# A change to a kernel

A Trainium2 kernel in raw Bass. Each change is traced through the code before it is run; then its result is given, and at the end why.

## The inputs

From the reference program:

~~~python
D_MODEL = 1024
BATCH = 1
SEQ = 1024
DEPTH = 2
DEC_BATCH = 8
DEC_SEQ = 1
PAST_LEN = 8192
PAGE_SIZE = 128
N_MIXERS = 2
N_DN_LAYERS = (DEPTH + 1) // 2
N_S5_LAYERS = DEPTH // 2
DN_QK_HEADS = 8
DN_V_HEADS = 16
DN_HEAD_K = 128
DN_HEAD_V = 128
DN_KEY_DIM = DN_QK_HEADS * DN_HEAD_K
DN_VAL_DIM = DN_V_HEADS * DN_HEAD_V
DN_CONV_DIM = 2 * DN_KEY_DIM + DN_VAL_DIM
DN_CONV_W = 4
DN_CHUNK = 64
DN_IN_DIM = DN_CONV_DIM + DN_VAL_DIM + 2 * DN_V_HEADS
S5_GROUP = 16
S5_GROUPS = D_MODEL // S5_GROUP
S5_STATE = 64
FFN_HIDDEN = -(-(8 * D_MODEL) // (3 * 256)) * 256
EPS = 1e-6
kernel_name = 'hybrid_gdn_s5_decoder_step'
~~~

The reference program's inputs, by name, type and shape:

~~~text
x_prompt: float32 [1, 1024, 1024]
x_sample: float32 [8, 1, 1024]
state_dn_ssm: float32 [1, 8, 16, 128, 128]
state_dn_conv: float32 [1, 8, 3, 4096]
state_s5_re: float32 [1, 8, 64, 64]
state_s5_im: float32 [1, 8, 64, 64]
norm_mix_g: float32 [2, 1024]
norm_ffn_g: float32 [2, 1024]
final_norm_g: float32 [1024]
w_dn_in: float32 [1, 1024, 6176]
dn_conv_w: float32 [1, 4, 4096]
dn_a_log: float32 [1, 16]
dn_dt_bias: float32 [1, 16]
dn_norm_g: float32 [1, 128]
w_dn_out: float32 [1, 2048, 1024]
s5_a_re: float32 [1, 64, 64]
s5_a_im: float32 [1, 64, 64]
s5_log_dt: float32 [1, 64]
s5_b_re: float32 [1, 64, 64, 16]
s5_b_im: float32 [1, 64, 64, 16]
s5_c_re: float32 [1, 64, 16, 64]
s5_c_im: float32 [1, 64, 16, 64]
s5_d: float32 [1, 1024]
w_s5_glu: float32 [1, 1024, 2048]
w_ffn_in: float32 [2, 1024, 5632]
w_ffn_out: float32 [2, 2816, 1024]
~~~

## The kernel

This version passes the check below. Parts that the changes do not touch are left out, as marked.

~~~python
import math
from contextlib import ExitStack
import itertools
import numpy as np
import concourse.bass as bass
from concourse import mybir
F32 = mybir.dt.float32
F32R = mybir.dt.float32r
ALU = mybir.AluOpType
AF = mybir.ActivationFunctionType
P = 128
D = 1024
KT = D // P
T = 1024
B = 8
N = T + B
NC3 = 3
NB = N // NC3
# ... lines 19 to 22 left out
UW = KT * P
# ... lines 24 to 28 left out
NBLK = T // STEP
G16 = 16
NPAIR = 32
PQ = 4
SR = NPAIR // PQ
XC = NBLK + 1 + B
UC = XC + B
# ... lines 36 to 38 left out
def build(nc, dr, plan):
    ctx = ExitStack()
    with ctx:
# ... lines 42 to 47 left out
        hhi = sb("hhi", [P, KT, N], F32R, hc)
        hlo = sb("hlo", [P, KT, N], F32R, hc)
# ... lines 50 to 53 left out
        whi = sb("whi", [P, 2, UW], F32R)
        wlo = sb("wlo", [P, 2, UW], F32R)
# ... lines 56 to 58 left out
        ps = ctx.enter_context(nc.psum_tensor("ps", [P, 8, 512], F32))
# ... lines 60 to 90 left out
        sems = {"PE": sem("pe_steps"), "ACT": sem("act_steps"), "DVE": sem("dve_steps"), "POOL": sem("pool_steps")}
        class Eng:
# ... lines 93 to 97 left out
            def go(self, ins, *names):
                ins.then_inc(sems[self.who], 1)
                self.n += 1
                for name in names:
                    if name is not None:
                        plan[(self.who, self.pfx + name)] = self.n
                return ins
# ... lines 105 to 108 left out
            def after(self, who, name):
                value = plan.get((who, self.pfx + name))
                if value is None:
                    plan["missing"].add((who, self.pfx + name))
                    value = 1
                self.until(who, value)
# ... lines 115 to 121 left out
            def mark(self):
                self.do(nc.scalar.activation(eps_t[:, 1:2], eps_t[:, 0:1], AF.Copy), "marked")
            def end(self):
                plan[(self.who, self.pfx + "end")] = self.n
            def bank(self, name):
                b = plan.get(("bank", self.pfx + name))
                if b is None:
                    plan["missing"].add(("bank", self.pfx + name))
                    b = 0
                return b
            def meet(self):
                for who in sems:
                    value = plan.get((who, self.pfx + "end"), 0)
# ... lines 135 to 138 left out
        for ph, per, cnt in (("prolog", 1, 1), ("mix", UNITS_MIX, HQK), ("ffn0", UNITS_FFN, FT // 2),
                             ("glu", UNITS_GLU, KT), ("ffn1", UNITS_FFN, FT // 2)):
# ... lines 141 to 159 left out
        stream += list(range(unit_base["glu"][0], unit_base["ffn1"][0])) + ffn_units("ffn1")
        place = {u: k for k, u in enumerate(stream)}
        glu0 = place[unit_base["glu"][0]]
        assert sorted(stream) == list(range(N_UNITS))
        def blk(n):
            return slice(n * NB, (n + 1) * NB)
        def unit(ph, i, u):
            base, per = unit_base[ph]
            return base + i * per + u
        def wait_weights(p, u):
            p.e.wait_ge(w_split, place[u] + 1)
            return place[u] % 2
        def project(p, u, bank, name, ready=None):
            s = wait_weights(p, u)
            for n in range(NC3):
                if ready is not None:
                    ready(n)
                out = ps[:, bank(n), 0:NB]
                k = 0
                for kt in range(KT):
                    w_h = whi[:, s, kt * P:(kt + 1) * P]
                    w_l = wlo[:, s, kt * P:(kt + 1) * P]
                    for w, r in ((w_h, hhi), (w_h, hlo), (w_l, hhi)):
                        ins = nc.tensor.matmul(out, w, r[:, kt, blk(n)], start=k == 0, stop=k == 3 * KT - 1)
                        k += 1
                p.go(ins, f"{name}{n}")
            plan[("PE", f"unit{u}")] = p.n
        def project_pair(p, units, banks, names, ready):
            at = [wait_weights(p, u) for u in units]
            for n in range(NC3):
                ready(n)
                for u, s, bank, name in zip(units, at, banks, names):
                    out = ps[:, bank(n), 0:NB]
                    k = 0
                    for kt in range(KT):
                        w_h = whi[:, s, kt * P:(kt + 1) * P]
                        w_l = wlo[:, s, kt * P:(kt + 1) * P]
                        for w, r in ((w_h, hhi), (w_h, hlo), (w_l, hhi)):
                            ins = nc.tensor.matmul(out, w, r[:, kt, blk(n)], start=k == 0, stop=k == 3 * KT - 1)
                            k += 1
                    p.go(ins, f"{name}{n}")
                    plan[("PE", f"unit{u}")] = p.n
        def project_out(p, u, half, rhi, rlo, bank):
            s = wait_weights(p, u)
            for mm in range(4):
                m = 4 * half + mm
                for n in range(NC3):
                    out = ps[:, bank(m, n), 0:NB]
                    k = 0
                    for kt in range(2):
                        c = kt * 512 + mm * P
                        for w, r in ((whi, rhi), (whi, rlo), (wlo, rhi)):
                            ins = nc.tensor.matmul(out, w[:, s, c:c + P], r[:, kt, blk(n)], start=k == 0, stop=k == 5)
                            k += 1
                    p.go(ins, f"out{m}.{n}")
            plan[("PE", f"unit{u}")] = p.n
        def add_out(v):
            for m in range(KT):
                for n in range(NC3):
                    v.after("PE", f"out{m}.{n}")
                    v.do(nc.vector.tensor_tensor(x[:, m, blk(n)], ps[:, 3 * (m % 2) + n, 0:NB], x[:, m, blk(n)], ALU.add), f"x{m}.{n}")
        LOGEXP = "natural_log_exp_and_others"
        RING = 6
        def ring(buf, k):
            return buf[:, :, :].rearrange("p a n -> p (a n)")[:, k % RING * NB:(k % RING + 1) * NB]
        def square_by(n, kt, last=False):
# ... lines 226 to 228 left out
        def sums(p, n, bank, last=False):
            w = "f" if last else ""
            b = bank("ACT", w + f"ln{n}")
            for kt in range(KT):
                p.after(square_by(n, kt, last), w + f"sq{n}.{kt}")
                p.go(nc.tensor.matmul(ps[:, b, 0:NB], ones[:, :], ring(nsq, KT * n + kt), start=kt == 0, stop=kt == KT - 1), w + f"ss{n}.{kt}")
        def square(e, n, kt, ready=None, last=False):
# ... lines 236 to 241 left out
            if e.who == "ACT":
                e.go(nc.scalar.activation(ring(nsq, k), x[:, kt, blk(n)], AF.Square), w + f"sq{n}.{kt}")
            else:
                e.go(nc.vector.tensor_tensor(ring(nsq, k), x[:, kt, blk(n)], x[:, kt, blk(n)], ALU.mult), w + f"sq{n}.{kt}")
        def root(a, n, last=False):
            w = "f" if last else ""
            a.after("PE", w + f"ss{n}.{KT - 1}")
            a.do(nc.scalar.activation(nr[:, blk(n)], ps[:, a.bank(w + f"ln{n}"), 0:NB], AF.Ln, bias=eps_t[:, 0:1], scale=1.0 / D), w + f"ln{n}")
            a.do(nc.scalar.activation(nr[:, blk(n)], nr[:, blk(n)], AF.Exp, scale=-0.5), w + f"rms{n}")
        def norm_blocks_act(a, ready=None):
            nc.scalar.preload_act_table_set(LOGEXP)
            mine = [(n, kt) for n in range(NC3) for kt in range(KT) if square_by(n, kt) == "ACT"]
            ahead = [s for s in mine if KT * s[0] + s[1] < KT + RING]
            rest = mine[len(ahead):]
            for n, kt in ahead:
                square(a, n, kt, ready)
            for n in range(NC3):
                root(a, n)
                for kt in range(KT):
                    a.after("DVE", f"h{n}.{kt}")
                    a.go(nc.scalar.activation(hhi[:, kt, blk(n)], ring(nh, KT * n + kt), AF.Copy), f"hi{n}.{kt}")
                    if rest and (n == 0 or kt < 2):
                        square(a, *rest.pop(0), ready)
        def norm_blocks_dve(v, gi, ready=None):
# ... lines 266 to 271 left out
            for k in range(NC3 * KT + 2):
                n, kt = divmod(k, KT)
                if n < NC3:
                    if k >= RING:
                        v.after("DVE", f"lo{(k - RING) // KT}.{(k - RING) % KT}")
                    v.after("ACT", f"rms{n}")
                    v.go(V.scalar_tensor_tensor(ring(nh, k), x[:, kt, blk(n)], gains[:, gi, kt:kt + 1], nr[:, blk(n)], ALU.mult, ALU.mult), f"h{n}.{kt}")
                if k >= 2:
                    n, kt = divmod(k - 2, KT)
                    v.after("ACT", f"hi{n}.{kt}")
                    v.go(V.tensor_tensor(hlo[:, kt, blk(n)], ring(nh, k - 2), hhi[:, kt, blk(n)].bitcast(F32), ALU.subtract), f"lo{n}.{kt}")
        def normed(p, n):
            p.after("DVE", f"lo{n}.{KT - 1}")
# ... lines 285 to 337 left out
        def pro_pe(p):
            p.e.wait_ge(const_ready, 1)
            def low_bank(who, name):
                plan[("bank", p.pfx + name)] = int(name[-1])
# ... lines 342 to 344 left out
            project(p, unit("prolog", 0, 0), lambda n: 3 + n, "ba", lambda n: normed(p, n))
# ... lines 346 to 352 left out
            p.go(nc.tensor.matmul(ps[:, 1, 0:128], bst[:, 6, 256:384], upin[:, :], start=True, stop=True), "row")
# ... lines 354 to 357 left out
        def pro_act(a):
            a.e.wait_ge(const_ready, 1)
            norm_blocks_act(a, lambda n, kt: a.e.wait_ge(in_x[n], 16) if kt == 0 or (n, kt) == (1, 4) else None)
            for n in range(NC3):
                a.after("PE", f"ba{n}")
                a.do(nc.scalar.activation(ba[:, blk(n)], ps[:, 3 + n, 0:NB], AF.Copy), "ba")
# ... lines 364 to 371 left out
            a.go(nc.scalar.activation(bst[:, 6, 0:128], ps[:, 1, 0:128], AF.Copy))
# ... lines 373 to 380 left out
        def pro_dve(v):
# ... lines 382 to 403 left out
            flat = lambda a_: a_.rearrange("p c h -> p (c h)")
# ... lines 405 to 474 left out
        def zone(a_):
            return slice(Z * a_, Z * a_ + Z)
        def of_p(r=slice(0, P)):
            return ps[r, LP, 0:4 * Z].rearrange("p (j n) -> p j n", n=Z)
        def of_ty(r=slice(0, P)):
# ... lines 480 to 484 left out
        def f4(a_):
            return a_.rearrange("p a b -> p (a b)")
        def gate_cols(q):
            return slice(QCH * CH * q, QCH * CH * (q + 1)) if q < NQ else slice(T, N)
        def gate_buf(w):
            return gsq[:, :, 0:w] if w > B else gsq[:, :, QCH * CH:]
        def chunk(q, c):
            return slice((QCH * q + c) * CH, (QCH * q + c + 1) * CH)
# ... lines 493 to 499 left out
        def mix_pe(p):
# ... lines 501 to 503 left out
            def use(b, who, name):
# ... lines 505 to 507 left out
                plan[("bank", p.pfx + name)] = b
                return b
            def take(who, name):
                nonlocal dense
                dense += 1
                b = DENSE[(dense - 1) % 7]
                if b in free:
                    free[b] = base + dense / 100
                return use(b, who, name)
# ... lines 517 to 520 left out
            def dense_steps(i, t):
                u = unit("mix", i, t)
                s = wait_weights(p, u)
                for n in range(NC3):
                    b = take("ACT", f"{i}.cv{t}.{n}" if t < 4 else f"{i}.z{t - 4}.{n}")
                    k = 0
                    for kt in range(KT):
                        w_h = whi[:, s, kt * P:(kt + 1) * P]
                        w_l = wlo[:, s, kt * P:(kt + 1) * P]
                        for w, r in ((w_h, hhi), (w_h, hlo), (w_l, hhi)):
                            ins = nc.tensor.matmul(ps[:, b, 0:NB], w, r[:, kt, blk(n)], start=k == 0, stop=k == 3 * KT - 1)
# ... lines 532 to 535 left out
                    if n == NC3 - 1:
                        plan[("PE", f"unit{u}")] = p.n
                    yield
            def gate(g, w, bank=take):
# ... lines 540 to 542 left out
            def norm(i, j):
                p.after("DVE", f"{i}.sq{j}")
                for n in range(NC3):
                    b = take("ACT", f"{i}.ln{j}.{n}")
                    p.go(nc.tensor.matmul(ps[:, b, 0:NB], ones[:, :], sqr[j][:, blk(n)], start=True, stop=True), f"{i}.nk{j}.{n}")
# ... lines 548 to 598 left out
            def out_piece(e, m, n, bank):
                u = unit("mix", e, 6 + m // 4)
# ... lines 601 to 604 left out
                for kt in range(2):
                    c = kt * 512 + (m % 4) * P
                    for w, r in ((whi, ohi), (whi, olo), (wlo, ohi)):
                        ins = nc.tensor.matmul(ps[:, b, 0:NB], w[:, s, c:c + P], r[:, kt, blk(n)], start=k == 0, stop=k == 5)
                        k += 1
                p.go(ins, f"{e}.out{m}.{n}")
                if n == NC3 - 1:
                    plan[("PE", f"unit{u}")] = p.n
# ... lines 613 to 705 left out
            for i in range(HQK):
                e = i - 1
                dense, base = (0 if i else 2), i * NQ * SLOTS - 1
                for k, _ in enumerate(dense_steps(i, 0)):
# ... lines 710 to 713 left out
                for k, _ in enumerate(dense_steps(i, 1)):
# ... lines 715 to 726 left out
                gram(i, 0, take)
# ... lines 728 to 738 left out
            for k in range(8):
                chain(e, NQ - 1, k)
                out_piece(e, k, 0, take)
            gate(f"{e}.{NQ - 1}.", QCH * CH)
            for n in (1, 2):
                for m in range(KT):
                    out_piece(e, m, n, take)
        def mix_act(a):
            A = nc.scalar
            def evac(i, t):
# ... lines 749 to 753 left out
                for n in range(NC3):
                    a.after("PE", g + f"c{t}.{n}")
                    src = ps[:, a.bank(g + f"cv{t}.{n}"), 0:NB]
                    a.go(A.activation(pre[:, t % 2, 3 + n * NB:3 + (n + 1) * NB], src, AF.Copy), g + f"pre{t}")
                    a.go(A.activation(qkv[:, t, blk(n)], src, AF.Copy, scale=cw[:, i, t, 3:4]), g + f"cv{t}.{n}", g + f"cv{t}")
# ... lines 759 to 761 left out
            def root(i, j):
                g = f"{i}."
                for n in range(NC3):
                    a.after("PE", g + f"nk{j}.{n}")
                    a.go(A.activation(sqr[j][:, blk(n)], ps[:, a.bank(g + f"ln{j}.{n}"), 0:NB], AF.Ln, bias=eps_t[:, 0:1]), g + f"ln{j}.{n}")
# ... lines 767 to 772 left out
            def gate_hi(g, cols, free):
# ... lines 774 to 776 left out
                a.go(A.activation(ohi[:, :, cols], qkv[:, 2:4, cols], AF.Copy), g + "ohi")
# ... lines 778 to 781 left out
            def spread_t(i, q):
                g = f"{i}.{q}."
                a.after("DVE", g + "TY4")
                for z in range(2):
                    a.go(A.activation(TOP[zone(z), :, zone(z)], TY[q % 2][zone(z), :, 0:Z], AF.Copy), g + "TOP")
            def spread_y(i, q, zones):
                for z in zones:
                    a.go(A.activation(YY[q % 2][zone(z), :, zone(z)], TY[q % 2][zone(z), :, Z:2 * Z], AF.Copy), f"{i}.{q}.YD")
            def fifth(i, q):
                g = f"{i}.{q}."
                a.after("PE", g + "PY5")
                a.go(A.activation(TOP[zone(1), :, 0:Z], of_ty(zone(1))[:, :, 0:Z], AF.Copy), g + "T5")
                for z in (2, 0):
                    a.go(A.activation(YY[q % 2][zone(z), :, zone(z + 1)], of_ty(zone(z))[:, :, Z:2 * Z], AF.Copy), g + "Y5")
            def chain(i, q, k):
# ... lines 797 to 799 left out
                if k % 4 == 1:
# ... lines 801 to 803 left out
                    for h in range(2):
                        a.go(A.activation(vnew[:, h], ps[:, CB, 256 + h * P:256 + (h + 1) * P], AF.Copy, scale=tg[:, 0, h, cc:cc + 1]), g + f"vn{c}")
                elif k % 4 == 2:
                    a.after("PE", g + f"o{c}")
                    a.go(A.activation(qkv[:, 2:4, chunk(q, c)], ps[:, CB, 0:256].rearrange("p (h n) -> p h n", h=2), AF.Copy), g + f"o{c}")
            def slot(i, q, s):
# ... lines 810 to 825 left out
                if s == 8 and h is not None:
# ... lines 827 to 830 left out
                    a.go(A.activation(drt, ps[0:B, a.bank(f"{i}.drow{h}"), 0:P], AF.Copy), f"{i}.drow{h}")
# ... lines 832 to 836 left out
                if s == 11:
                    a.after("PE", g + "vT")
                    a.go(A.activation(f4(VB), ps[:, a.bank(g + "vb"), :], AF.Copy), g + "vb")
# ... lines 840 to 853 left out
            for i in range(HQK):
# ... lines 855 to 886 left out
                for t in range(2):
                    for n in range(NC3):
                        a.after("PE", g + f"c{4 + t}.{n}")
                        a.go(A.activation(zb[:, t, blk(n)], ps[:, a.bank(g + f"z{t}.{n}"), 0:NB], AF.Silu), g + f"z{t}.{n}")
                A.preload_act_table_set(LOGEXP)
                for q in range(NQ):
                    gq = f"{i}.{q}."
                    for l in range(1, 7):
                        slot(i, q, 2 * (l - 1))
                        a.after("PE", gq + f"P{l}")
                        if l < 6:
                            if l > 1:
                                a.after("PE", gq + f"PY{l - 1}")
                            a.go(A.activation(PP, of_p(), AF.Copy), gq + f"P{l}")
                        else:
                            a.go(A.activation(PP6[H:P], ps[H:P, LP, 0:4 * H].rearrange("p (j n) -> p j n", n=H), AF.Copy), gq + "P6")
# ... lines 903 to 917 left out
        def mix_dve(v):
# ... lines 919 to 1036 left out
            def add_x(e, m, n):
                v.after("PE", f"{e}.out{m}.{n}")
                v.go(V.tensor_tensor(x[:, m, blk(n)], ps[:, v.bank(f"{e}.x{m}.{n}"), 0:NB], x[:, m, blk(n)], ALU.add), f"{e}.x{m}.{n}")
# ... lines 1040 to 1177 left out
        def rotation(p):
            held = [None] * 8
            turn = 0
            def take(who, name):
                nonlocal turn
                b = turn % 8
                if held[b] is not None:
                    p.after(*held[b])
                held[b] = (who, name)
                plan[("bank", p.pfx + name)] = b
                turn += 1
                return b
            return take
        def ffn_pe(ph):
            def body(p):
                take = rotation(p)
                sums(p, 0, take)
                sums(p, 1, take)
                def block_ready(n):
                    if n == 1:
                        sums(p, 2, take)
                    normed(p, n)
                for f in range(NF + 1):
                    if f < NF:
                        if f == 0:
                            project_pair(p, (unit(ph, 0, 0), unit(ph, 0, 1)), (lambda n: take("ACT", f"sg0.0.{n}"), lambda n: take("DVE", f"ab0.0.{n}")), ("g0.0.", "u0.0."), block_ready)
                        for j in range(1 if f == 0 else 0, 2):
                            project(p, unit(ph, f, 2 * j), lambda n: take("ACT", f"sg{f}.{j}.{n}"), f"g{f}.{j}.")
                            if ph == "ffn0" and j == 0 and 0 <= f - 3 < SR:
                                table_pe(p, f - 3, take)
                            project(p, unit(ph, f, 2 * j + 1), lambda n: take("DVE", f"ab{f}.{j}.{n}"), f"u{f}.{j}.")
                    if f >= 1:
                        e = f - 1
                        p.after("DVE", f"alo{e}.1.{NC3 - 1}")
                        def piece(m, n):
                            s = wait_weights(p, unit(ph, e, 4 + m // 4))
                            out = ps[:, take("DVE", f"x{e}.{m}.{n}"), 0:NB]
                            q = 0
                            for kt in range(2):
                                c = kt * 512 + m % 4 * P
                                for w, r in ((whi, ahi), (whi, alo), (wlo, ahi)):
                                    ins = nc.tensor.matmul(out, w[:, s, c:c + P], r[:, e % 2, kt, blk(n)], start=q == 0, stop=q == 5)
                                    q += 1
                            p.go(ins, f"out{e}.{m}.{n}")
                            if n == NC3 - 1:
                                plan[("PE", f"unit{unit(ph, e, 4 + m // 4)}")] = p.n
                        if f == NF:
                            for n in range(NC3):
                                for m in range(KT):
                                    piece(m, n)
                                if n:
                                    sums(p, n - 1, take, True)
                            sums(p, NC3 - 1, take, True)
# ... lines 1231 to 1235 left out
        def store_y(a, n, k0, k1):
            a.after("DVE", f"y{n}.{k1 - 1}")
            nc.scalar.dma_start(dr["y"][:, k0:k1, blk(n)], x[:, k0:k1, blk(n)]).then_inc(out_y, 16)
        def ffn_act(ph):
            def body(a):
                norm_blocks_act(a)
                for f in range(NF + 1):
                    if ph == "ffn0":
                        table_act_start(a, f)
                    if f < NF:
                        if f >= 2:
                            a.after("PE", f"out{f - 2}.{KT - 1}.{NC3 - 1}")
                        for j in range(2):
                            for n in range(NC3):
                                a.after("PE", f"g{f}.{j}.{n}")
                                if f >= 1:
                                    a.after("DVE", f"ab{f - 1}.{j}.{n}")
                                a.go(nc.scalar.activation(sg[:, j, blk(n)], ps[:, a.bank(f"sg{f}.{j}.{n}"), 0:NB], AF.Silu), f"sg{f}.{j}.{n}")
# ... lines 1254 to 1258 left out
                            for n in range(NC3):
                                a.after("DVE", f"ab{f}.{j}.{n}")
                                a.go(nc.scalar.activation(ahi[:, f % 2, j, blk(n)], ab[:, j, blk(n)], AF.Copy), f"ahi{f}.{j}.{n}")
# ... lines 1262 to 1284 left out
        def ffn_dve(ph):
            def body(v):
                V = nc.vector
                norm_blocks_dve(v, 1 if ph == "ffn0" else 3)
                def low(f, j, n):
                    v.after("ACT", f"ahi{f}.{j}.{n}")
                    v.go(V.tensor_tensor(alo[:, f % 2, j, blk(n)], ab[:, j, blk(n)], ahi[:, f % 2, j, blk(n)].bitcast(F32), ALU.subtract), f"alo{f}.{j}.{n}")
# ... lines 1292 to 1294 left out
                for f in range(NF + 1):
                    if f < NF:
# ... lines 1297 to 1303 left out
                        for j in range(2):
                            for n in range(NC3):
                                v.after("PE", f"u{f}.{j}.{n}")
                                v.after("ACT", f"sg{f}.{j}.{n}")
                                v.go(V.tensor_tensor(ab[:, j, blk(n)], ps[:, v.bank(f"ab{f}.{j}.{n}"), 0:NB], sg[:, j, blk(n)], ALU.mult), f"ab{f}.{j}.{n}")
# ... lines 1309 to 1318 left out
                    if f >= 1:
                        e = f - 1
                        ends = f == NF
                        for m, n in ([(m, n) for n in range(NC3) for m in range(KT)] if ends else [(m, n) for m in range(KT) for n in range(NC3)]):
                            v.after("PE", f"out{e}.{m}.{n}")
                            v.go(V.tensor_tensor(x[:, m, blk(n)], ps[:, v.bank(f"x{e}.{m}.{n}"), 0:NB], x[:, m, blk(n)], ALU.add), f"x{e}.{m}.{n}")
# ... lines 1325 to 1327 left out
                if ph == "ffn1":
                    for n in range(NC3):
                        v.after("ACT", f"frms{n}")
                        for kt in range(KT):
                            v.after("DVE", f"x{NF - 1}.{kt}.{n}")
                            v.go(V.scalar_tensor_tensor(x[:, kt, blk(n)], x[:, kt, blk(n)], gains[:, 4, kt:kt + 1], nr[:, blk(n)], ALU.mult, ALU.mult), f"y{n}.{kt}")
# ... lines 1334 to 1336 left out
        ab = sb("ab", [P, 2, N])
        n_sq, n_r, n_h = sg, sb("n_r", [P, N]), ab
        rf = {"sg": sg, "ab": ab}
# ... lines 1340 to 1362 left out
        TCP, TWT = 2 * PQ * 9 * G16, 2 * PQ * P
        TABW = TCP + TWT + 2 * PQ * P
# ... lines 1365 to 1367 left out
        uu = [s_(f"uu{k}", [P, 2 * PQ, UC]) for k in range(3)]
        xp = [s_(f"xp{k}", [P, 2, PQ, XC]) for k in range(2)]
        ee0 = s_("ee0", [P, 2, PQ, NBLK])
        vv = s_("vv", [P, 2, PQ, UC])
# ... lines 1372 to 1375 left out
        yg = s_("yg", [P, 2 * PQ, XC])
        s5c.close()
        EEW, HSW = 2 * PQ * NBLK, STEP * UC
# ... lines 1379 to 1382 left out
        wtl = [t_[:, 0:TWT].rearrange("p (a q n) -> p a q n", a=2, q=PQ) for t_ in tabs5]
        cpl = [t_[:, TWT:TWT + TCP].rearrange("p (a q k c) -> p a q k c", a=2, q=PQ, c=G16) for t_ in tabs5]
        htl = [t_[:, TCP + TWT:TABW].rearrange("p (g n) -> p g n", n=P) for t_ in tabs5]
        yl = ab[:, :, :].rearrange("p a n -> p (a n)")[:, 0:STEP * XC]
        yl3 = yl.rearrange("p (j n) -> p j n", n=XC)
# ... lines 1388 to 1391 left out
        keep_u = nc.dram_tensor("keep_u", (SR, P, STEP, UC), F32, kind="Internal").ap()
        keep_y = nc.dram_tensor("keep_y", (SR, P, STEP, XC), F32, kind="Internal").ap()
        keep_ht = keep_tab[:, :, TCP + TWT:TABW].rearrange("r (c j) (q g n) -> r j g c q n", j=STEP, g=2, n=P)
        KP = (STEP - 1) * G16
        def rnd(a_, r):
            return a_[..., r * PQ:(r + 1) * PQ]
        def table_dve(v, f):
            V = nc.vector
            C1, C2, C3 = 6.28125, 0.0019350051879882812, 2 * math.pi - 6.28125 - 0.0019350051879882812
            if f == 0:
                for dst, shift in ((3, 0.0), (4, math.pi / 2)):
                    yield v.spend(190, V.tensor_scalar(R(5), R(2), 1.0 / (2 * math.pi), shift / (2 * math.pi), ALU.mult, ALU.add))
# ... lines 1404 to 1408 left out
                    yield v.spend(190, V.tensor_scalar(R(6), R(6), shift, math.pi * (1 - 1e-7), ALU.add, ALU.min))
                    yield v.spend(190, V.tensor_scalar(R(dst), R(6), -math.pi * (1 - 1e-7), None, ALU.max), "red")
# ... lines 1411 to 1474 left out
            if 0 <= r < SR:
# ... lines 1476 to 1488 left out
                for g2 in range(2):
                    h = slice(64 * g2, 64 * g2 + 64)
                    yield v.spend(224, V.tensor_copy(bbd[h, :, :, G16 * g2:G16 * g2 + G16], bbq[h]))
                c4 = [cq[:, c].unsqueeze(2).to_broadcast([P, PQ, 9, G16]) for c in range(2)]
                l4 = [rnd(lam[:, c], r).rearrange("p k q -> p q k").unsqueeze(3).to_broadcast([P, PQ, 9, G16]) for c in range(2)]
                fl = lambda a_: a_.rearrange("p q k c -> p (q k c)")
# ... lines 1495 to 1526 left out
        def table_pe(p, r, take):
            p.after("DVE", f"bp{r}")
            for c in range(2):
                b = take("ACT", f"wt{r}.{c}")
                for pi in range(PQ):
                    ins = nc.tensor.transpose(ps[:, b, pi * P:(pi + 1) * P], bp[:, c, pi].rearrange("p a b -> p (a b)"), ident[:, :])
                p.go(ins, f"wt{r}.{c}")
            b = take("ACT", f"kk{r}")
            for pi in range(PQ):
                for c in range(2):
                    ins = nc.tensor.matmul(ps[0:32, b, pi * P:(pi + 1) * P], bbd[:, c, pi], cp[:, c, pi, 0:STEP].rearrange("p a b -> p (a b)"), start=c == 0, stop=c == 1)
            p.go(ins, f"K{r}")
        def table_act_start(a, f):
            A = nc.scalar
            r = f - 4
            if 0 <= r < SR:
                a.after("DVE", f"dd{r}")
                for j in range(STEP):
                    for g2 in range(2):
                        A.dma_start(keep_ht[r, j, g2], kk[G16 * g2:G16 * g2 + G16, :, KP - G16 * j:KP - G16 * j + P]).then_inc(kk_kept, 16)
# ... lines 1547 to 1552 left out
        def table_act_drain(a, r):
# ... lines 1554 to 1559 left out
            for c in range(2):
                a.after("PE", f"wt{r}.{c}")
                a.go(A.activation(wt[:, c].rearrange("p a b -> p (a b)"), ps[:, a.bank(f"wt{r}.{c}"), :], AF.Copy), f"wt{r}.{c}")
            a.after("PE", f"K{r}")
            a.do(A.activation(kk[:, :, KP:KP + P], ps[0:32, a.bank(f"kk{r}"), :].rearrange("p (q n) -> p q n", n=P), AF.Copy), f"kk{r}")
# ... lines 1565 to 1567 left out
        def s5_tables(s, r):
            sp = s.e
            if r >= 4:
                s.after("PE", f"y{r - 2}.1")
                s.after("DVE", f"xp{r - 2}")
# ... lines 1573 to 1588 left out
        def s5_sync(s, more_weights):
            sp = s.e
            s.begin("s5", 0)
            def inputs(r):
# ... lines 1593 to 1595 left out
                sp.dma_start(uu[r % 3][:, :, :], keep_u[r].rearrange("(g c) j n -> (c j) g n", c=G16)).then_inc(uu_in[r], 16)
            def samples(r):
                if r >= 2:
                    s.after("PE", f"y{r - 2}.1")
                    s.after("DVE", f"xp{r - 2}")
                    s.after("POOL", f"sto{r - 2}")
                sp.dma_start(xp[r % 2][:, :, :, NBLK + 1:XC], dr["s5i"][r]).then_inc(xp_in[r], 16)
# ... lines 1603 to 1605 left out
            for who in ("PE", "ACT", "DVE"):
                s.until(who, plan.get((who, "ffn00.end"), 1))
# ... lines 1608 to 1616 left out
            s.after("POOL", "zero")
# ... lines 1618 to 1624 left out
            for r in range(SR):
# ... lines 1626 to 1631 left out
                s.after("ACT", f"ge{r}")
                for j in range(STEP):
                    sp.dma_start(keep_y[r].rearrange("(g c) j n -> j c g n", c=G16)[j], yg[G16 * j:G16 * (j + 1), :, :]).then_inc(y_store, 16)
# ... lines 1635 to 1638 left out
                s.after("POOL", f"sto{r}")
                sp.dma_start(dr["s5o"][r], sto[r % 2][:, :, :, :]).then_inc(s5_out[r % 2], 16)
                if r:
                    s.after("ACT", f"hi{r - 1}")
                    s.after("POOL", f"lo{r - 1}")
                sp.wait_ge(y_store, 16 * STEP * (r + 1))
                sp.dma_start(yl, keep_y[r].rearrange("p j n -> p (j n)")).then_inc(y_in, 16)
        def s5_pool(g):
            G = nc.gpsimd
            g.begin("s5", 0)
            for who in ("PE", "ACT", "DVE"):
                g.until(who, plan.get((who, "ffn00.end"), 1))
# ... lines 1651 to 1653 left out
            g.e.wait_ge(kk_kept, 32 * STEP * SR)
            for o in range(2):
                g.go(G.memset(xp[o][:, :, :, 0], 0.0), "zero")
            for r in range(SR):
                o = r % 2
                lr, li = (rnd(lam[:, c, 1], r).unsqueeze(2).to_broadcast([P, PQ, B]) for c in range(2))
                sr, si = xp[o][:, 0, :, NBLK + 1:XC], xp[o][:, 1, :, NBLK + 1:XC]
                g.after("ACT", f"vv{r}")
                g.e.wait_ge(xp_in[r], 16)
                if r >= 2:
                    g.e.wait_ge(s5_out[o], 16 * (r // 2))
                for c, (m0, m1, o_) in enumerate(((sr, si, ALU.subtract), (si, sr, ALU.add))):
                    g.do(G.tensor_tensor(sml[:, 0], m0, lr, ALU.mult))
                    g.do(G.tensor_tensor(sml[:, 1], m1, li, ALU.mult))
                    g.do(G.tensor_tensor(sml[:, 0], sml[:, 0], sml[:, 1], o_))
                    g.do(G.tensor_tensor(sto[o][:, c, :, 1:1 + B], sml[:, 0], vv[:, c, :, XC:UC], ALU.add), f"smp{r}")
                g.after("DVE", f"xp{r}")
                for c in range(2):
                    g.do(G.tensor_copy(sto[o][:, c, :, 0], xp[o][:, c, :, NBLK]), f"sto{r}")
                if r:
                    g.after("ACT", f"hi{r - 1}")
                    low_y(g, G, r - 1)
            g.end()
        def low_y(e, E, r):
            yt = yl3[:, :, 0:NBLK].rearrange("p j c -> p c j")
            lt = hlo[:, r, 0:T].rearrange("p (c j) -> p c j", j=STEP)
            ht_ = hhi[:, r, 0:T].bitcast(F32).rearrange("p (c j) -> p c j", j=STEP)
            e.go(E.tensor_tensor(lt, yt, ht_, ALU.subtract))
            e.do(E.tensor_tensor(hlo[:, r, T:N], yl3[:, 0, NBLK + 1:XC], hhi[:, r, T:N].bitcast(F32), ALU.subtract), f"lo{r}")
        def s5_dve(v):
            V = nc.vector
            for k in range(2):
                v.go(V.memset(hs[k][:, :, NBLK:UC], 0.0), "hz")
            def scaled(kt):
                if kt >= 2:
                    v.e.wait_ge(u_store[kt - 2], 16)
                else:
                    v.after("DVE", "hz")
                ho = hs[kt % 2]
                i0 = x[:, kt, 0:T].rearrange("p (c j) -> p c j", j=STEP)
                i1 = n_r[:, 0:T].rearrange("p (c j) -> p c j", j=STEP)
                v.go(V.scalar_tensor_tensor(ho[:, :, 0:NBLK].rearrange("p j c -> p c j"), i0, gains[:, 2, kt:kt + 1], i1, ALU.mult, ALU.mult))
                v.go(V.scalar_tensor_tensor(ho[:, 0, NBLK + 1:XC], x[:, kt, T:N], gains[:, 2, kt:kt + 1], n_r[:, T:N], ALU.mult, ALU.mult))
                v.go(V.scalar_tensor_tensor(ho[:, STEP - 1, XC:UC], x[:, kt, T:N], gains[:, 2, kt:kt + 1], n_r[:, T:N], ALU.mult, ALU.mult), f"hs{kt}")
            for kt in range(5):
                scaled(kt)
            for r in range(SR):
                o = r % 2
                v.after("ACT", f"vv{r}")
                v.e.wait_ge(tab_in[r], 32)
                vr, vi = vv[:, 0, :, 0:NBLK], vv[:, 1, :, 0:NBLK]
                er, ei = ees5[r][:, 0], ees5[r][:, 1]
                v.go(V.tensor_tensor(r1[:, 0], vr, er, ALU.mult))
                v.go(V.tensor_tensor(r2[:, 0], vi, ei, ALU.mult), f"m{r}.0")
                v.go(V.tensor_tensor(r1[:, 1], vi, er, ALU.mult))
                v.go(V.tensor_tensor(r2[:, 1], vr, ei, ALU.mult), f"m{r}.1")
                v.after("DVE", f"m{r}.0")
                v.go(V.tensor_tensor(r1[:, 0], r1[:, 0], r2[:, 0], ALU.add), f"s{r}.0")
                v.after("DVE", f"m{r}.1")
                v.go(V.tensor_tensor(r1[:, 1], r1[:, 1], r2[:, 1], ALU.subtract), f"s{r}.1")
                for c in range(2):
                    v.after("DVE", f"s{r}.{c}")
                    for pi in range(PQ):
                        m8 = R(19)[:, r * PQ + pi:r * PQ + pi + 1].to_broadcast([P, NBLK])
                        v.go(V.tensor_tensor_scan(r1[:, c, pi], m8, r1[:, c, pi], 0.0, ALU.mult, ALU.add), f"scan{r}.{c}")
                if r >= 2:
                    v.after("PE", f"y{r - 2}.1")
                    v.after("POOL", f"sto{r - 2}")
                xr, xi = xp[o][:, 0, :, 1:NBLK + 1], xp[o][:, 1, :, 1:NBLK + 1]
                v.after("DVE", f"scan{r}.0")
                v.go(V.tensor_tensor(xr, r1[:, 0], er, ALU.mult))
                v.go(V.tensor_tensor(r2[:, 1], r1[:, 0], ei, ALU.mult), f"b{r}.0")
                v.after("DVE", f"scan{r}.1")
                v.go(V.tensor_tensor(xi, r1[:, 1], er, ALU.mult))
                v.go(V.tensor_tensor(r2[:, 0], r1[:, 1], ei, ALU.mult), f"b{r}.1")
                v.after("DVE", f"b{r}.1")
                v.go(V.tensor_tensor(xi, xi, r2[:, 1], ALU.add))
                v.go(V.tensor_tensor(xr, xr, r2[:, 0], ALU.subtract), f"xp{r}")
                for kt in ((5, 6), (7,))[r] if r < 2 else ():
                    scaled(kt)
# ... lines 1734 to 1739 stand in the diff
                p.e.wait_ge(uu_in[r], 16)
                if r:
                    p.after("ACT", f"vv{r - 1}")
                for c in range(2):
# ... lines 1744 to 1750 stand in the diff
                p.e.wait_ge(tab_in[r], 32)
                p.e.wait_ge(xp_in[r], 16)
# ... lines 1753 to 1773 stand in the diff
                o = r % 2
                if r:
                    a.after("DVE", f"s{r - 1}.1")
# ... lines 1777 to 1793 stand in the diff
                a.go(A.activation(hhi[:, r, 0:T].rearrange("p (c j) -> p c j", j=STEP), yt, AF.Copy))
                a.do(A.activation(hhi[:, r, T:N], yl3[:, 0, NBLK + 1:XC], AF.Copy), f"hi{r}")
            inner(0)
            for r in range(SR):
                if r + 1 < SR:
                    inner(r + 1)
                outer(r)
                if r:
                    high(r - 1)
# ... lines 1803 to 1809 stand in the diff
                if free[b] is not None:
                    p.after(*free[b])
# ... lines 1812 to 1822 stand in the diff
                    if m >= 1:
                        a.after("DVE", f"ab{m - 1}.{n}")
                    a.go(nc.scalar.activation(rf["sg"][:, 0, blk(n)], ps[:, k % 8, 0:NB], AF.Sigmoid), f"sig{m}.{n}")
                    k += 1
# ... lines 1827 to 1833 stand in the diff
                    if m >= 1:
                        v.after("DVE", f"x{m - 1}.{n}")
                    v.go(V.tensor_tensor(rf["ab"][:, 0, blk(n)], ps[:, k % 8, 0:NB], rf["sg"][:, 0, blk(n)], ALU.mult), f"ab{m}.{n}")
                    k += 1
                k += 3
                for n in range(NC3):
                    v.after("DVE", f"ab{m}.{n}")
                    v.go(V.tensor_tensor(x[:, m, blk(n)], x[:, m, blk(n)], rf["ab"][:, 0, blk(n)], ALU.add), f"x{m}.{n}")
        PH = [("prolog", 1), ("mix", 1), ("ffn0", 1), ("s5", 1), ("glu", 1), ("ffn1", 1)]
        nothing = lambda e: None
        base_nrm = (nsq, nr, nh)
        block = ctx.enter_context(nc.Block())
        def program(who, eng, table):
            nonlocal nsq, nr, nh
            E = Eng(who, eng)
            for ph, cnt in PH:
                if ph == "prolog":
                    nsq, nr, nh = base_nrm
                else:
                    nsq, nr, nh = n_sq, n_r, n_h
                for i in range(cnt):
                    E.begin(ph, i)
                    table[ph](E)
                    E.end()
                    E.meet()
        @block.sync
        def _(sp):
            for k, (dst, src) in enumerate(((gains, "gains"), (alog, "alog"), (cw, "cw"), (ng, "ng"), (par, "par"))):
                sp.dma_start(dst[tuple([slice(None)] * len(dst.shape))], dr[src]).then_inc(in_par, 16)
            sp.dma_start(dskip[:, :, :], dr["d"].rearrange("(q m) k -> m k q", m=32), allow_slow_non_contiguous=True).then_inc(in_par, 16)
            for n in range(NC3):
                sp.dma_start(x[:, :, blk(n)], dr["x"][:, :, blk(n)]).then_inc(in_x[n], 16)
            def weights(k0, k1):
                for k in range(k0, k1):
                    if k >= 2:
                        sp.wait_ge(w_split, k - 1)
                    sp.dma_start(wraw[:, k % 2, :], dr["w"][stream[k]]).then_inc(w_loaded[k % 2], 16)
            E = Eng("SP", sp)
            E.begin("mix", 0)
            done = 0
            for i in range(HQK + 1):
                k = 4 if i == 0 else place[unit("mix", 0, 5)] + 5 if i == 1 else place[unit("mix", i - 2, 7)] + 3
                weights(done, k)
                done = k
                mix_rows(E, i)
            weights(done, glu0)
            S = Eng("SP", sp)
            s5_early(S)
            weights(glu0, glu0 + 2)
            s5_sync(S, lambda: weights(glu0 + 2, glu0 + 4))
            weights(glu0 + 4, N_UNITS)
        @block.gpsimd
        def _(pool):
            G = nc.gpsimd
            G.memset(ones[:, :], 1.0)
            G.memset(wtick[:, :], 0.0)
            G.memset(eps_t[:, 0:1], EPS).then_inc(const_ready, 1)
            G.memset(incl[:, :], 3.0e38)
            G.memset(wide, 1.0).then_inc(const_ready, 1)
            pool.wait_ge(const_ready, 2)
            def select(out, in_, pattern, base, cm, op=ALU.is_ge, fill=0.0):
                return G.affine_select(out=out, in_=in_, compare_op=op, fill=fill, base=base, pattern=pattern, channel_multiplier=cm)
            select(ident[:, :], ones[:, :], [[-1, P]], 0, 1, ALU.is_equal)
            select(upin[:, :], ones[:, :], [[1, P]], 0, -1)
            select(incl[:, :], incl[:, :], [[1, P]], 0, -1, fill=-30000.0)
            select(slow[:, :], ones[:, :], [[-1, P]], -1, 1).then_inc(const_ready, 1)
            for l in range(LV):
                m = wide[:, l].rearrange("p (a t b) -> p a t b", t=2, b=1 << l)
                G.memset(m[:, :, 0, :], 0.0).then_inc(const_ready, 1) if l == 0 else G.memset(m[:, :, 0, :], 0.0).then_inc(lev_done, 1)
            pool.wait_ge(const_ready, 4)
            pool.wait_ge(lev_done, LV - 1)
            for l in range(LV):
                s = 1 << l
                m = wide[:, l].rearrange("p (a t b) -> p a t b", t=2, b=s)[:, :, 1, :]
                select(m, m, [[-2 * s, P // (2 * s)], [0, s]], 0, 1).then_inc(lev_done, 1)
                pool.wait_ge(lev_done, LV - 1 + 2 * l + 1)
                select(m, m, [[2 * s, P // (2 * s)], [0, s]], s - 1, -1).then_inc(lev_done, 1)
            pool.wait_ge(lev_done, 3 * LV - 1)
            done = 3 * LV - 1
            for z in range(4):
# ... lines 1914 to 1925 left out
            def split(k0, k1):
                for k in range(k0, k1):
                    slot = k % 2
                    pool.wait_ge(w_loaded[slot], 16 * (k // 2 + 1))
                    if k >= 2:
                        pool.wait_ge(sems["PE"], plan.get(("PE", f"unit{stream[k - 2]}"), 1))
                    G.tensor_tensor(wtick[:, 1:2], wtick[:, 0:1], wtick[:, 0:1], ALU.add)
                    G.tensor_copy(whi[:, slot, :], wraw[:, slot, :]).then_inc(w_hi, 1)
                    pool.wait_ge(w_hi, k + 1)
                    G.tensor_tensor(wlo[:, slot, :], wraw[:, slot, :], whi[:, slot, :].bitcast(F32), ALU.subtract).then_inc(w_split, 1)
            split(0, glu0 + 2)
            s5_pool(Eng("POOL", pool))
            split(glu0 + 2, N_UNITS)
        act_t = {"prolog": pro_act, "mix": mix_act, "ffn0": ffn_act("ffn0"), "s5": s5_act, "glu": glu_act, "ffn1": ffn_act("ffn1")}
        dve_t = {"prolog": pro_dve, "mix": mix_dve, "ffn0": ffn_dve("ffn0"), "s5": s5_dve, "glu": glu_dve, "ffn1": ffn_dve("ffn1")}
        pe_t = {"prolog": pro_pe, "mix": mix_pe, "ffn0": ffn_pe("ffn0"), "s5": s5_pe, "glu": glu_pe, "ffn1": ffn_pe("ffn1")}
# ... lines 1942 to 1959 left out
def program(nc, plan):
    ins, outs = _shapes()
# ... lines 1962 to 1964 left out
    build(nc, dr, plan)
def kernel(**inp):
    import concourse.bacc as _bacc
    from concourse.bass_utils import run_bass_kernel_spmd as _run
    I = {k: np.asarray(v) for k, v in inp.items()}
    A = {}
# ... lines 1971 to 2020 left out
    plan = {}
    for _ in range(2):
        plan["missing"] = set()
        nc = _bacc.Bacc("TRN2", target_bir_lowering=False, num_devices=1)
        program(nc, plan)
    assert not plan["missing"], plan["missing"]
# ... lines 2027 to 2046 left out
~~~

## The check

Each version is built for the chip and then run in the instruction-level simulator with its race detector on. The run must end, and the outputs must be finite and agree with the reference within bounds. A version can fail by a data race, a semaphore race, a deadlock, NaN or inf, wrong values, a read of memory that it has not written, or a refusal by the build. The simulator fills memory that was never written with NaN and refuses most reads of bytes that still belong to an earlier tile.

## Change 1, to the kernel above

~~~diff
--- before.py
+++ after.py
@@ -1734,6 +1734,8 @@
                 v.after("DVE", f"xp{r}")
             v.after("ACT", f"hi{SR - 1}")
             low_y(v, V, SR - 1)
+        def glu_bank(j, n):
+            return (3 * j + n + 6) % 8
         def s5_pe(p):
             def inner(r):
                 p.e.wait_ge(wt_in[r], 16)
@@ -1744,7 +1746,8 @@
                     for pi in range(PQ):
                         for g2 in range(2):
                             h = slice(64 * g2, 64 * g2 + 64)
-                            ins = nc.tensor.matmul(ps[h, 2 * c + pi // 3, (pi % 3) * UC:(pi % 3 + 1) * UC], wtl[r][:, c, pi, h], uu[r % 3][:, 2 * pi + g2, :], start=True, stop=True)
+                            b, k = (c, pi) if pi < 3 else (2, c)
+                            ins = nc.tensor.matmul(ps[h, b, k * UC:(k + 1) * UC], wtl[r][:, c, pi, h], uu[r % 3][:, 2 * pi + g2, :], start=True, stop=True)
                     p.go(ins, f"vv{r}.{c}")
             def outer(r):
                 o = r % 2
@@ -1753,21 +1756,49 @@
                 p.after("DVE", f"xp{r}")
                 if r:
                     p.after("ACT", f"ge{r - 1}")
-                acc = lambda g2, pi: ps[:, 4 + 2 * g2 + pi // 3, (pi % 3) * XC:(pi % 3 + 1) * XC]
-                for pi in range(PQ):
+                acc = lambda g2, pi: ps[:, 3 + g2, pi * XC:(pi + 1) * XC] if pi < 3 else ps[:, 5, g2 * XC:(g2 + 1) * XC]
+                def state(pi, c, g2):
+                    h = slice(64 * g2, 64 * g2 + 64)
+                    nc.tensor.matmul(acc(g2, pi), cpl[r][h, c, pi, 1:9].rearrange("p k c -> p (k c)"), xp[o][h, c, pi, :], start=c == 0, stop=False)
+                def lags(pi, g2):
+                    g = 2 * pi + g2
+                    p.go(nc.tensor.matmul(acc(g2, pi), htl[r][:, g, :], uu[r % 3][:, g, 0:XC], start=False, stop=True), f"y{r}.{g2}", f"z{r}" if pi == 3 else None)
+                for pi in range(3):
                     for c in range(2):
                         for g2 in range(2):
-                            h = slice(64 * g2, 64 * g2 + 64)
-                            nc.tensor.matmul(acc(g2, pi), cpl[r][h, c, pi, 1:9].rearrange("p k c -> p (k c)"), xp[o][h, c, pi, :], start=c == 0, stop=False)
+                            state(pi, c, g2)
                     for g2 in range(2):
-                        g = 2 * pi + g2
-                        ins = nc.tensor.matmul(acc(g2, pi), htl[r][:, g, :], uu[r % 3][:, g, 0:XC], start=False, stop=True)
-                        p.go(ins, f"y{r}.{g2}")
+                        lags(pi, g2)
+                for g2 in range(2):
+                    for c in range(2):
+                        state(3, c, g2)
+                    lags(3, g2)
+            def ahead(j, n, kts):
+                s = wait_weights(p, unit("glu", 0, j))
+                for kt in kts:
+                    p.after("ACT", f"hi{kt}")
+                    p.after("POOL", f"lo{kt}")
+                    w_h = whi[:, s, kt * P:(kt + 1) * P]
+                    w_l = wlo[:, s, kt * P:(kt + 1) * P]
+                    for q, (w, a_) in enumerate(((w_h, hhi), (w_h, hlo), (w_l, hhi))):
+                        ins = nc.tensor.matmul(ps[:, glu_bank(j, n), 0:NB], w, a_[:, kt, blk(n)], start=kt == 0 and q == 0, stop=False)
+                p.go(ins, f"ahead{j}.{n}")
             inner(0)
             for r in range(SR):
                 if r + 1 < SR:
                     inner(r + 1)
                 outer(r)
+                if r >= 2:
+                    for n in range(2):
+                        ahead(0, n, (r - 2,))
+            for n in range(2):
+                ahead(0, n, (KT - 2,))
+            p.after("ACT", f"vv{SR - 1}")
+            ahead(0, 2, range(KT - 1))
+            for n in range(2):
+                ahead(1, n, range(KT - 1))
+            p.after("ACT", f"ge{SR - 1}")
+            ahead(1, 2, range(KT - 1))
         def s5_act(a):
             A = nc.scalar
             def inner(r):
@@ -1777,17 +1808,16 @@
                     a.after("POOL", f"smp{r - 1}")
                 for c in range(2):
                     a.after("PE", f"vv{r}.{c}")
-                    for p0, p1 in ((0, 3), (3, PQ)):
-                        a.go(A.activation(vv[:, c, p0:p1], ps[:, 2 * c + p0 // 3, 0:(p1 - p0) * UC].rearrange("p (a b) -> p a b", b=UC), AF.Copy), f"vv{r}")
+                    a.go(A.activation(vv[:, c, 0:3], ps[:, c, 0:3 * UC].rearrange("p (a b) -> p a b", b=UC), AF.Copy), f"vv{r}")
+                a.go(A.activation(vv[:, :, 3], ps[:, 2, 0:2 * UC].rearrange("p (a b) -> p a b", b=UC), AF.Copy), f"vv{r}")
             def outer(r):
                 if r:
                     a.e.wait_ge(y_store, 16 * STEP * r)
+                d4 = yg[:, :, :].rearrange("p (q g) n -> p q g n", g=2)
+                a.after("PE", f"z{r}")
                 for g2 in range(2):
-                    a.after("PE", f"y{r}.{g2}")
-                    for p0, p1 in ((0, 3), (3, PQ)):
-                        y3 = ps[:, 4 + 2 * g2 + p0 // 3, 0:(p1 - p0) * XC].rearrange("p (a b) -> p a b", b=XC)
-                        d3 = yg[:, :, :].rearrange("p (q g) n -> p q g n", g=2)[:, p0:p1, g2]
-                        a.go(A.activation(d3, y3, AF.Gelu_apprx_tanh), f"ge{r}")
+                    a.go(A.activation(d4[:, 0:3, g2], ps[:, 3 + g2, 0:3 * XC].rearrange("p (a b) -> p a b", b=XC), AF.Gelu_apprx_tanh), f"ge{r}")
+                a.go(A.activation(yg[:, 6:8], ps[:, 5, 0:2 * XC].rearrange("p (a b) -> p a b", b=XC), AF.Gelu_apprx_tanh), f"ge{r}")
             def high(r):
                 a.e.wait_ge(y_in, 16 * (r + 1))
                 yt = yl3[:, :, 0:NBLK].rearrange("p j c -> p c j")
@@ -1803,7 +1833,7 @@
             high(SR - 1)
         def glu_pe(p):
             free = [None] * 8
-            k = 0
+            k = 6
             def take(drain):
                 nonlocal k
                 b = k % 8
@@ -1812,11 +1842,22 @@
                 free[b] = drain
                 k += 1
                 return b
-            for m in range(KT):
+            kt = KT - 1
+            for j, (name, drain) in enumerate((("a", ("DVE", "ab")), ("b", ("ACT", "sig")))):
+                s = wait_weights(p, unit("glu", 0, j))
+                for n in range(NC3):
+                    out = ps[:, take((drain[0], f"{drain[1]}0.{n}")), 0:NB]
+                    w_h = whi[:, s, kt * P:(kt + 1) * P]
+                    w_l = wlo[:, s, kt * P:(kt + 1) * P]
+                    for q, (w, a_) in enumerate(((w_h, hhi), (w_h, hlo), (w_l, hhi))):
+                        ins = nc.tensor.matmul(out, w, a_[:, kt, blk(n)], start=False, stop=q == 2)
+                    p.go(ins, f"{name}0.{n}")
+                plan[("PE", f"unit{unit('glu', 0, j)}")] = p.n
+            for m in range(1, KT):
                 project(p, unit("glu", m, 0), lambda n: take(("DVE", f"ab{m}.{n}")), f"a{m}.")
                 project(p, unit("glu", m, 1), lambda n: take(("ACT", f"sig{m}.{n}")), f"b{m}.")
         def glu_act(a):
-            k = 3
+            k = 9
             for m in range(KT):
                 for n in range(NC3):
                     a.after("PE", f"b{m}.{n}")
@@ -1827,7 +1868,7 @@
                 k += 3
         def glu_dve(v):
             V = nc.vector
-            k = 0
+            k = 6
             for m in range(KT):
                 for n in range(NC3):
                     v.after("ACT", f"sig{m}.{n}")
~~~

### Trace

1. Hunks in order.
- `glu_bank(j, n)`: `(3j+n+6)%8`, so j=0 gives banks 6, 7, 0 and j=1 gives 1, 2, 3.
- s5_pe inner: pi<3 goes to bank c, pi=3 to bank 2 at column c*UC.
- s5_pe outer: pi<3 goes to bank 3+g2, pi=3 to bank 5 at column g2*XC; new name `z{r}`; new `state`, `lags`.
- `ahead` in s5_pe: partial GLU sums for kt 0..6 into the glu banks, reading whi, wlo, hhi, hlo.
- s5_act inner and outer: drains regrouped to banks 0, 1, 2 and 3, 4, 5.
- glu_pe: k=6, m=0 does only kt=7 with start=False. glu_act k=9, glu_dve k=6.

2. Sizes. `STEP` is hidden, but yg is stored in STEP pieces of G16=16 partitions, so STEP=8, NBLK=128, XC=137, UC=145, NB=344. Three UC are 435 columns, three XC 411, two UC 290, two XC 274, and NB is 344. All are within 512 fp32, one bank.

3. Inner, bank 2. Does c=1 disturb c=0? The outputs are `ps[h, 2, 0:145]` and `ps[h, 2, 145:290]`, each `start=True, stop=True`. The PSUM page of the Trainium skill says a first matmul clears bits over bank × quadrants, not data. Nothing accumulates here, so c=0's values remain. ACT reads bank 0 after `vv{r}.0` while PE may be in banks 1 and 2. It reads bank 1 after `vv{r}.1`, and bank 2 afterwards on the same queue, behind the same wait. The bank is quiet then: the next inner waits `p.after("ACT", f"vv{r - 1}")`, and `go` overwrites the plan entry, so that value is the third drain, bank 2's.

4. The vv layout. `vv[:, :, 3]` is [P, 2, 145]; the source `(a b)` has a=c. This matches `k = c`. DVE and POOL wait on `vv{r}`, which is now the bank-2 drain. Overwriting vv still follows the `s{r-1}.1` and `smp{r-1}` waits kept in front of the loop.

5. Outer, pi<3. For pi=0: c=0 starts banks 3 and 4, c=1 adds, then lags adds and stops in each. pi=1 starts at column 137 of bank 3 only after pi=0's group there has finished. No open group loses its bits.

6. Outer, pi=3, bank 5. Could the second group's start clear the first's bits mid-sum? The loop is g2 outside: state(3,0,0) start, state(3,1,0), lags(3,0) stop, and only then state(3,0,1) start. The first group is complete. Row tiles: g2=0 states use rows 0-63, g2=1 states rows 64-127, and different row tiles may not hit one bank at once. Between them stands lags(3,0) with K=128, which occupies all rows, and the TensorE page has MATMULs start and complete in program order. A row-64 matmul cannot run beside a row-0 one across it.

7. The name `z{r}`. At pi=3 it is recorded for g2=0 and then overwritten for g2=1, so it is the last outer matmul. `y{r}.1` is that same instruction, so the users that free xp and the tables by `y{r-2}.1` still wait for every read. ACT waits z{r} before banks 3, 4, 5. PE's next outer waits `ge{r-1}`, whose last entry is the bank-5 drain. `yg[:, 6:8]` is 2*pi+g2 for pi=3, in order g2=0, 1, as in bank 5. The y_store wait in front of the yg writes is kept.

8. `ahead`, banks 6 and 7. At r=2 kt=0 starts both; r=7 adds kt=5; the trailing loop adds kt=6. inner and outer now use 0 to 5 only, and no engine reads 6 or 7 in this phase. The ffn0 users of those banks are behind `meet`. The group stays open while other banks start theirs; clearing is confined to the starting bank.

9. `ahead` operands. hhi[:, kt] is written by `high(kt)` as a `go` plus a `do`, with `hi{kt}` naming the second increment, so the count covers both. `lo{kt}` from POOL: `low_y(e, E, r-1)` runs for r=1..7, giving lo0..lo6. kt never exceeds 6 in ahead, so lo7, made by DVE, is not asked of POOL. The names exist; the missing assertion holds.

10. Weights. Are glu units 0 and 1 split before s5? POOL runs `split(0, glu0 + 2)` before `s5_pool`, and SP issues `weights(glu0, glu0 + 2)` before `s5_sync`. Values glu0+1 and glu0+2 are reached. The slots must survive until glu: `split(glu0+2, ...)` comes after s5_pool and waits `unit{stream[k-2]}`, which glu_pe sets after its kt=7 matmuls.

11. Can the new PE waits close a cycle? At r=2, PE has issued inner(3) and outer(2), then waits hi0 and lo0. hi0 needs y_in from SP's trip 0: ge0, sto0, y_store, all dependent on outer(0). It also needs ACT to have passed inner(1) and outer(1), both already issued by PE. lo0 needs POOL trip 1: vv1, xp1, sto1. At r=7 the wait is hi5, lo5: ACT trip 6 needs vv7 and z6, already issued. Tail: hi6 needs z7, issued; lo6 needs xp7, which depends on y5.1 and sto5. SP's `more_weights` needs w_split glu0+1 and glu0+2, met before. The placement of table, input and sample loads in SP's loop is left out; the visible `samples` and `s5_tables` waits name y two trips behind, and inside its r loop PE is already two outers ahead of the awaited hi.

12. Late ahead banks. ahead(0,2) takes bank 0, ahead(1,0) bank 1, ahead(1,1) bank 2, after `p.after("ACT", "vv7")`: all three drains done. ahead(1,2) takes bank 3 after `ge7`. Each starts at kt=0, q=0 and covers range(7).

13. glu_pe. take from k=6 yields 6, 7, 0 for a and 1, 2, 3 for b, equal to glu_bank. start=False accumulates on bits set by ahead over the same 128 partitions and 344 columns; nothing has started a group in those banks since. kt=7 needs hi7 and DVE's lo7: end/meet of s5 stands between. Products are w_h·hhi, w_h·hlo, w_l·hhi for kt 0..7, 24 terms as in `project`.

14. Drain indices. ACT k=9, 10, 11 → banks 1, 2, 3, then +3 → 15; PE's b for m=1 uses k=15..17. DVE k=6, 7, 8 → 6, 7, 0, then 12; PE's a for m=1 uses 12..14, banks 4, 5, 6. Bank 6 there waits `ab0.0`, stored in `free`. At m=7 PE's a uses 48..50, and DVE's k is 6+42=48. DVE reads after sig, which follows b, which follows a on PE.

15. Weighing. No fault found. The riskiest access is the GLU partial sum held open in banks 6 and 7 and finished in another phase; it closes because `glu_bank` equals `take` from 6 and bank 0 to 5 traffic never starts there. Residual doubt lies in hidden SP loop order. The forecast is a pass.

Verdict before the run: it passes the check (chance of passing: 88 in 100).

### Result

The version failed with a data race.

~~~text
PsumBankConflict: PSUM bank conflict (core 0): PE WRITE(ps) and the earlier PE WRITE(ps) both use PSUM bank 5, partitions 0-31, and nothing orders them: the earlier instruction is PE instruction #16530 and engine PE is only synchronized with PE instructions through #16494. PSUM collision: two Tensor Engine matmuls from different row tiles (stationary operands at SBUF partitions 0 and 64, tiling mode 64x128) write the same PSUM bank quadrant (partitions 0-127 and 0-127) without ordering. The PE array runs different row tiles of one tiling mode concurrently; on trn2 this is NRT error 1004 (PSUM_COLLISION) at 4 or more fp32 columns per matmul and silently wrong sums at 1-2 columns.
Prior Instruction I-32294 :  PE Matmult out=[dt.float32@ps_set+2560:[[4096, 128], [1, 137]]] in=[dt.float32@xp0_set+959:[[1096, 64], [1, 137]], dt.float32@hraw_set+3080:[[16512, 64], [1, 128]]] start_tensor_calc=False stop_tensor_calc=False tile_size=(64, 128) tile_position=(0, 0) 
Current Instruction I-32296 :  PE Matmult out=[dt.float32@ps_set+2697:[[4096, 128], [1, 137]]] in=[dt.float32@xp0_set+70555:[[1096, 64], [1, 137]], dt.float32@hraw_set+1059272:[[16512, 64], [1, 128]]] start_tensor_calc=True stop_tensor_calc=False tile_size=(64, 128) tile_position=(64, 0) 
~~~

## Trying a fix

Both writes are PE's, in `outer`. `ps_set+2560` is 5*512: bank 5, column 0, the slot of `state(3, 1, 0)` with stationary partitions 0-63. `ps_set+2697` is 137 columns on: `state(3, 0, 1)`, partitions 64-127, `start=True`. Only `lags(3, 0)` stands between them. Queue order is no ordering for two row tiles of mode 64x128, and PE is synchronized only through #16494, short of #16530. The new `acc` line set this off: it puts both `g2` slots of pi=3 into bank 5, where the old one kept the row halves in separate banks. Banks 3 and 4 still hold one half each, and the next trip is ordered by `ge{r - 1}`. A repair that keeps both slots in bank 5 must make the `g2=1` states wait for completion of the `g2=0` group. `y{r}.0` names its last matmul; another bank would collide with the eight-bank layout.

~~~diff
--- before.py
+++ after.py
@@ -1771,4 +1771,6 @@
                         lags(pi, g2)
                 for g2 in range(2):
+                    if g2:
+                        p.after("PE", f"y{r}.0")
                     for c in range(2):
                         state(3, c, g2)
~~~

The last entry of `y{r}.0` is `lags(3, 0)`, issued just before the wait, so the wait cannot block on later work, and it puts #16530 behind a completed increment. The full layout and the open sums stay as the change made them. The remaining risks are the left-out body of `until`, used here for PE on its own semaphore, and a fault in the `ahead` waits or the left-out SP loop that the first one hid. A pass is expected. Chance of passing: 88 in 100.

The patched version passed the check.

The run confirms that the wait on `y{r}.0` closes the conflict and that `until` serves PE on its own semaphore; the patched version was not run on a chip. "another bank would collide with the eight-bank layout" is false: bank 2 uses 2·145 = 290 columns, so 137 more fit, with further waits.

## Why change 1 failed

The rule comes from the message and the PSUM page of the Trainium skill: different row tiles must not write one bank and quadrant at once, and software must order them. Before the change the bank choice protected these lines, with no wait needed between the two halves.

Harm on a chip is unclear. The PSUM page reports measured collisions between row tiles; whether a full-height matmul in between separates them stays open here.

The trace in hindsight. The forecast was wrong. Step 6 raised the right question and closed it too early: "A row-64 matmul cannot run beside a row-0 one across it." It took a K=128 matmul for a fence, which this check does not accept. The TensorE page's program order says only that starts and ends come in order. The same page shows row tiles overlapping under that order, with starts about 4 ns apart.

The removed line was the clue: `ps[:, 4 + 2 * g2 + pi // 3, ...]` gave g2=0 banks 4 and 5 and g2=1 banks 6 and 7. For pi<3 the new `3 + g2` keeps that separation, and step 5 passed it without naming it.

The recounted sizes and bank indices of the other steps agree with the code, and the patched version passed with them unchanged. Step 11 has one slip and one omission, neither of which changes its answer. It calls sto0 dependent on outer(0), but the printed waits in front of it in `s5_pool` include none on that. It leaves out that ACT must also have passed inner(2) before `high(0)`; PE has issued that one too.

To carry over. When a change packs PSUM outputs into fewer banks, list the operand start partitions of every matmul per bank. Two row tiles of one tiling mode in one bank and quadrant need a wait or an explicit drain between them, and this checker does not accept an intervening full-height matmul on the same queue.
